# A change to a kernel

A Trainium2 kernel in Tile for eight cores. Each change is traced through the code before it is run; then its result is given, and at the end why.

## The inputs

From the reference program:

~~~python
D_MODEL = 2048
BATCH = 1
SEQ = 256
DEPTH = 2
CHUNK = 64
N_MIXERS = 2
N_A = (DEPTH + N_MIXERS - 1) // N_MIXERS
N_B = DEPTH // N_MIXERS
A_HEADS = 16
A_HEAD_DIM = D_MODEL // A_HEADS
A_LEFT_CHUNKS = 8
A_PAD = A_LEFT_CHUNKS * CHUNK
A_BAND = (A_LEFT_CHUNKS + 1) * CHUNK
A_REL_CLIP = 128
B_HEADS = 8
B_QK_DIM = D_MODEL // (2 * B_HEADS)
B_V_DIM = 2 * B_QK_DIM
Q_BLOCK = 128
T5_BUCKETS = 32
T5_MAX_DIST = 128
D_FF = 4 * D_MODEL
EPS = 1e-6
NEG_INF = -1e30
kernel_name = "hybrid_chunkband_diffattn_sqrelu_trunk"
_drawn_inputs = setup_float32
def setup_float32(seed: int = 0) -> dict:
    key = jax.random.key(0)
    ks = jax.random.split(key, 12)
    f32 = jnp.float32
    x = jax.random.normal(ks[0], (BATCH, SEQ, D_MODEL), f32)
    norm_g = 1.0 + 0.05 * jax.random.normal(ks[1], (DEPTH, 4, D_MODEL), f32)
    a_w_qkv = jax.random.normal(ks[2], (N_A, D_MODEL, 3 * D_MODEL), f32) * D_MODEL ** -0.5
    a_w_o = jax.random.normal(ks[3], (N_A, D_MODEL, D_MODEL), f32) * D_MODEL ** -0.5
    a_rel_bias = 0.5 * jax.random.normal(ks[4], (N_A, 2 * A_REL_CLIP + 1, A_HEADS), f32)
    b_w_qkv = jax.random.normal(ks[5], (N_B, D_MODEL, 3 * D_MODEL), f32) * D_MODEL ** -0.5
    b_w_o = jax.random.normal(ks[6], (N_B, D_MODEL, D_MODEL), f32) * D_MODEL ** -0.5
    b_lambda = 0.1 * jax.random.normal(ks[7], (N_B, 4, B_QK_DIM), f32)
    b_subln_g = 1.0 + 0.05 * jax.random.normal(ks[8], (N_B, B_V_DIM), f32)
    t5_bias = 0.5 * jax.random.normal(ks[9], (T5_BUCKETS, B_HEADS), f32)
    w_up = jax.random.normal(ks[10], (DEPTH, D_MODEL, D_FF), f32) * D_MODEL ** -0.5
    w_down = jax.random.normal(ks[11], (DEPTH, D_FF, D_MODEL), f32) * D_FF ** -0.5
    return {"x": x, "norm_g": norm_g, "a_w_qkv": a_w_qkv, "a_w_o": a_w_o,
            "a_rel_bias": a_rel_bias, "b_w_qkv": b_w_qkv, "b_w_o": b_w_o,
            "b_lambda": b_lambda, "b_subln_g": b_subln_g, "t5_bias": t5_bias,
            "w_up": w_up, "w_down": w_down}
def setup_float32(seed=0):
    import zlib
    import numpy as np
    out = dict(_drawn_inputs(seed))
    spreads = {}
    factors = {}
    for name, (base, spread) in spreads.items():
        noise = np.random.default_rng([zlib.crc32(name.encode()), seed]).standard_normal(out[name].shape)
        drawn = base * np.exp(spread * noise) if base else spread * noise
        out[name] = jnp.asarray(drawn.astype(out[name].dtype))
    for name, factor in factors.items():
        out[name] = (out[name] * factor).astype(out[name].dtype)
    return out
def setup_inputs():
    return {k: jnp.asarray(v).astype(jnp.bfloat16) for k, v in setup_float32(0).items()}
~~~

## The kernel

This version passes the check below.

~~~python
import math
import numpy as np
import concourse.bass as bass
from concourse import mybir
from concourse.masks import make_identity
F32 = mybir.dt.float32
BF = mybir.dt.bfloat16
ALU = mybir.AluOpType
ACT = mybir.ActivationFunctionType
AX = mybir.AxisListType
D = 2048
EPS = 1e-6
NEG = -1e30
GROUPS = [list(range(8))]
ALL = ("core_a", "core_b", "hbm")
T5_RUNS = [(0, 165, 15), (165, 192, 14), (192, 210, 13), (210, 224, 12), (224, 233, 11),
           (233, 240, 10), (240, 244, 9), (244, 248, 8), (248, 249, 7), (249, 250, 6),
           (250, 251, 5), (251, 252, 4), (252, 253, 3), (253, 254, 2), (254, 255, 1),
           (255, 256, 0), (256, 257, 17), (257, 258, 18), (258, 259, 19), (259, 260, 20),
           (260, 261, 21), (261, 262, 22), (262, 263, 23), (263, 267, 24), (267, 271, 25),
           (271, 278, 26), (278, 287, 27), (287, 301, 28), (301, 319, 29), (319, 346, 30),
           (346, 383, 31)]
def input_shard_spec():
    return {
        "a_w_o": (None, ALL, None),
        "b_w_o": (None, ALL, None),
        "a_rel_bias": (None, None, ALL),
        "t5_bias": (None, ALL),
        "w_up": (None, None, ALL),
        "w_down": (None, ALL, None),
    }
def kernel(tc, ins, outs):
    nc = tc.nc
    from contextlib import ExitStack
    with ExitStack() as es:
        _body(tc, nc, ins, outs, es)
def _body(tc, nc, ins, outs, es):
    out = outs[0]
    const = es.enter_context(tc.sbuf_pool(name="const", bufs=1))
    wpool = es.enter_context(tc.sbuf_pool(name="wts", bufs=1))
    work = es.enter_context(tc.sbuf_pool(name="work", bufs=2))
    dram = es.enter_context(tc.tile_pool(name="dram", bufs=1, space=bass.MemoryType.DRAM))
    psb = es.enter_context(tc.psum_pool(name="psb", bufs=4))
    psa = es.enter_context(tc.psum_pool(name="psa", bufs=2))
    psn = es.enter_context(tc.psum_pool(name="psn", bufs=2))
    nc.scalar.preload_act_table_set("natural_log_exp_and_others")
    xs = [work.tile([128, D], BF, tag="po", name=f"x_{h}") for h in range(2)]
    nc.sync.dma_start(out=xs[0][:, 0:1024], in_=ins["x"][0, 0:128, 0:1024])
    g_raw = const.tile([128, 128], BF, name="g_raw")
    nc.scalar.dma_start(out=g_raw[:], in_=ins["norm_g"].rearrange("l i (c p) -> (l i c) p", p=128))
    nc.scalar.dma_start(out=xs[0][:, 1024:2048], in_=ins["x"][0, 0:128, 1024:2048])
    rb = const.tile([1, 257, 2], BF, name="rb")
    nc.scalar.dma_start(out=rb[:], in_=ins["a_rel_bias"][:, :, :])
    pid = nc.sync.partition_id()
    inflight = []
    moved = [0]
    T_LOAD = 11.5
    def wload(dst, src, depth):
        i = nc.sync.dma_start(out=dst, in_=src)
        if len(inflight) >= depth:
            tc.add_manual_dep(i.ins, inflight[-depth].ins.name,
                              mybir.DependencyInfo(mybir.DependencyClass.Sync, mybir.DependencyReason.DATA),
                              reason="pace weight loads")
        inflight.append(i)
        moved[0] += 1
    def avail():
        return T_LOAD + 0.82 * moved[0] + 0.9
    wq, wv, wo, wu, wd, at = {}, {}, {}, {}, {}, {}
    x16 = []
    def load_attn(layer, depth):
        nm = "a" if layer == 0 else "b"
        src = ins[f"{nm}_w_qkv"][0].rearrange("(c p) (j n) -> p c j n", p=128, j=3)
        wq[layer], wv[layer] = [], []
        for i in range(4):
            t = wpool.tile([128, 4, 2, 256], BF, tag="wq", bufs=8, name=f"wq{layer}_{i}")
            for j in range(2):
                wload(t[:, :, j, :], src[:, 4 * i:4 * i + 4, j, bass.ds(pid * 256, 256)], depth)
            wq[layer].append(t)
            at["q", layer, i] = avail()
            if (layer, i) == (0, 2):
                nc.sync.dma_start(out=xs[1][:], in_=ins["x"][0, 128:256, :])
                moved[0] += 2
        for i in range(4):
            t = wpool.tile([128, 4, 256], BF, tag="wv", bufs=8, name=f"wv{layer}_{i}")
            wload(t[:], src[:, 4 * i:4 * i + 4, 2, bass.ds(pid * 256, 256)], depth)
            wv[layer].append(t)
            at["v", layer, i] = avail()
        for h in range(2 if layer == 0 else 0):
            t = work.tile([128, 256], BF, tag="x16", bufs=2, name=f"x16_{h}")
            nc.sync.dma_start(out=t[:], in_=ins["x"][0, bass.ds(pid * 16 + 128 * h, 16), :].rearrange(
                "t (b f) -> (t b) f", b=8))
            x16.append(t)
        t = wpool.tile([128, 2, D], BF, tag="wo", bufs=2, name=f"wo{layer}")
        for n in range(2):
            for k in range(2):
                wload(t[:, k, n * 1024:(n + 1) * 1024],
                      ins[f"{nm}_w_o"][0, k * 128:(k + 1) * 128, n * 1024:(n + 1) * 1024], depth)
        wo[layer] = t
        at["o", layer] = avail()
    def load_up(layer, i, depth):
        src = ins["w_up"][layer].rearrange("(c p) n -> p c n", p=128)
        t = wpool.tile([128, 16, 256], BF, tag="wm", bufs=8, name=f"wu{layer}_{i}")
        for j in range(4):
            wload(t[:, 4 * j:4 * j + 4, :], src[:, 4 * j:4 * j + 4, i * 256:(i + 1) * 256], depth)
        wu[layer, i] = t
        at["u", layer, i] = avail()
    def load_down(layer, i, depth):
        src = ins["w_down"][layer].rearrange("(k p) n -> p k n", p=128)
        t = wpool.tile([128, 8, 512], BF, tag="wm", bufs=8, name=f"wd{layer}_{i}")
        for j in range(4):
            wload(t[:, 2 * j:2 * j + 2, :], src[:, 2 * j:2 * j + 2, i * 512:(i + 1) * 512], depth)
        wd[layer, i] = t
        at["d", layer, i] = avail()
    load_attn(0, 5)
    idb = const.tile([128, 128], BF, name="idb")
    make_identity(nc, idb[:])
    flip = const.tile([128, 128], BF, name="flip")
    nc.gpsimd.memset(flip[:], 0.0)
    nc.gpsimd.affine_select(out=flip[:], in_=flip[:], compare_op=ALU.not_equal, fill=1.0,
                            base=-127, pattern=[[1, 128]], channel_multiplier=1)
    ones = const.tile([128, 128], BF, name="ones")
    nc.vector.memset(ones[:], 1.0 / D)
    onec = const.tile([128, 1], BF, name="onec")
    nc.vector.memset(onec[:], 1.0 / 256)
    one128 = const.tile([128, 128], F32, name="one128")
    nc.vector.memset(one128[:], 1.0)
    def gb(l, i):
        return gT[:, 4 * l + i, :].unsqueeze(2).broadcast_to([128, 16, 16])
    def bt(r):
        return r[:].unsqueeze(1).broadcast_to([128, 16, 16])
    epsc = const.tile([128, 1], F32, name="epsc")
    nc.vector.memset(epsc[:], EPS)
    def rsqrt(r, st):
        nc.scalar.activation(r, st, ACT.Ln, bias=epsc[:])
        nc.scalar.activation(r, r, ACT.Exp, scale=-0.5)
    sel8 = const.tile([128, 8, 128], BF, name="sel8")
    nc.vector.memset(sel8[:], 0.0)
    wz = const.tile([128, 512], BF, name="wz")
    nc.vector.memset(wz[:], 0.0)
    def keep_warm(n):
        for k in range(n):
            pw = psb.tile([128, 512], F32, tag="b", name="pw")
            nc.tensor.matmul(pw[:], lhsT=wz[:, 0:128], rhs=wz[:], start=True, stop=True)
    keep_warm(5)
    gp = psn.tile([128, 128], BF, tag="n", name="gp")
    nc.tensor.transpose(gp[:], g_raw[:], idb[:])
    gT = const.tile([128, 8, 16], F32, name="gT")
    nc.vector.tensor_copy(gT[:].rearrange("p a c -> p (a c)"), gp[:])
    def behind(i, j):
        tc.add_manual_dep(i.ins, j.ins.name,
                          mybir.DependencyInfo(mybir.DependencyClass.NoSync, mybir.DependencyReason.DATA),
                          reason="order")
    order = {}
    def first_norm(h):
        x = xs[h]
        yield (0.0, 0.0, 0, 9.5 + 9.0 * h)
        ya = [work.tile([128, 8, 128], BF, tag="ag", bufs=6, name="y0") for _ in range(2)]
        ss = work.tile([128, 2], F32, tag="ss", name="ss")
        for q in range(4):
            yield (0.26, 0.0, 0, 11.4 + 8.8 * h + 0.6 * (q // 2))
            pt = psb.tile([128, 4, 128], BF, tag="b", name="px")
            for k in range(4):
                c = 4 * q + k
                nc.tensor.transpose(pt[:, k, :], x[:, c * 128:(c + 1) * 128], idb[:])
            s = slice(4 * (q % 2), 4 * (q % 2) + 4)
            if q != 1:
                order["y0", h] = nc.vector.tensor_tensor(
                    out=ya[q // 2][:, s, :], in0=pt[:],
                    in1=gT[:, 0, 4 * q:4 * q + 4].unsqueeze(2).broadcast_to([128, 4, 128]), op=ALU.mult)
            else:
                for k in range(4):
                    i = nc.scalar.activation(ya[0][:, 4 + k, :], pt[:, k, :], ACT.Copy, scale=gT[:, 0, 4 + k:5 + k])
        for j in range(2):
            junk = work.tile([128, 1024], BF, tag="xn", bufs=1, name="junk")
            k = nc.scalar.activation(junk[:], x[:, j * 1024:(j + 1) * 1024], ACT.Square, accum_out=ss[:, j:j + 1])
            if j == 0:
                behind(k, i)
        r = work.tile([128, 1], F32, tag="r0", name="r0")
        nc.vector.tensor_tensor(out=r[:], in0=ss[:, 0:1], in1=ss[:, 1:2], op=ALU.add)
        nc.scalar.activation(r[:], r[:], ACT.Ln, bias=epsc[:], scale=1.0 / D)
        nc.scalar.activation(r[:], r[:], ACT.Exp, scale=-0.5)
        dg = work.tile([128, 128], F32, tag="dg", bufs=1, name="dg")
        nc.vector.tensor_scalar(dg[:], idb[:], r[:], None, op0=ALU.mult)
        R = work.tile([128, 8, 16], F32, tag="R", bufs=4, name="R")
        spawn(5 + h, spread(dg, R, h))
        return (lambda c: ya[c // 8][:, c % 8, :]), R
    def spread(dg, R, h):
        yield (0.3, 0.0, 0, 16.5 + 9.5 * h)
        pr = psn.tile([128, 128], F32, tag="n", name="pr")
        nc.tensor.matmul(pr[:], lhsT=one128[:], rhs=dg[:], start=True, stop=True)
        nc.vector.tensor_copy(R[:].rearrange("p r t -> p (r t)"), pr[:])
    res, msq, U = [None] * 2, [None] * 2, [None] * 2
    def residual(h):
        yield (0.13, 0.0, 2.6, 26.0 + 1.5 * h)
        px = psn.tile([128, 2, 16, 8], BF, tag="n", name="px16")
        for e in range(2):
            nc.tensor.transpose(px[:, e].rearrange("p t b -> p (t b)"), x16[h][:, e * 128:(e + 1) * 128], idb[:])
        t = const.tile([128, 16, 16], F32, name=f"res{h}")
        nc.vector.tensor_copy(t[:].rearrange("p (b e) t -> p e t b", e=2), px[:])
        res[h] = t
        sq = work.tile([128, 16, 16], BF, tag="sq", bufs=1, name="sq")
        nc.vector.tensor_tensor(out=sq[:], in0=t[:], in1=t[:], op=ALU.mult)
        yield (0.42, 1.2, 2.6, 0)
        st = psn.tile([128, 16], F32, tag="n", name="st0")
        for c in range(16):
            nc.tensor.matmul(st[:], lhsT=ones[:], rhs=sq[:, c, :], start=(c == 0), stop=(c == 15))
        m = const.tile([128, 3, 16], F32, name=f"msq{h}")
        nc.vector.tensor_copy(m[:, 2, :], st[:])
        msq[h] = m
        set_u(h, 0, 2)
    def set_u(h, l, i):
        u = const.tile([128, 16, 16], F32, name=f"U{h}_{l}_{i}", tag=f"U{h}")
        nc.vector.tensor_tensor(out=u[:], in0=res[h][:], in1=gb(l, i), op=ALU.mult)
        U[h] = u
    def gather(src, r, h):
        dst = [work.tile([128, 8, 8, 16], BF, tag="ag", bufs=6, name="ag") for _ in range(2)]
        R = work.tile([128, 8, 16], F32, tag="R", bufs=4, name="R")
        with tc.collective(replica_groups=GROUPS, shared_outs=[d[:] for d in dst] + [R[:]], sems=3,
                           stream=f"g{h}") as cc:
            n = [cc.remote_dma_broadcast_einops(
                dst[j][:].rearrange("p r c t -> p r (c t)"), src[j][:].rearrange("p c t -> p (c t)"),
                remote_sem=cc.sems[j], repeat="R p f -> S p R f") for j in range(2)]
            n.append(cc.remote_dma_broadcast_einops(R[:], r[:], remote_sem=cc.sems[2], repeat="R p f -> S p R f"))
            for j, d in enumerate(dst + [R]):
                cc.wait_inc(cc.sems[j], n[j], acquire=[d[:]], expected_ns=2000)
        return (lambda c: dst[c // 8][:, :, c % 8, :]), R
    def exchange(po, h):
        dst = [work.tile([128, 1536], BF, tag="rxa", name="rxa"), work.tile([128, 512], BF, tag="rxb", name="rxb")]
        with tc.collective(replica_groups=GROUPS, shared_outs=[d[:] for d in dst], sems=2, stream=f"a{h}") as cc:
            n = [0, 0]
            for lo, hi in ((0, 1024), (1024, 1536), (1536, 2048)):
                j, off = (1, 1536) if lo == 1536 else (0, 0)
                n[j] += cc.remote_dma_broadcast_einops(
                    dst[j][:, lo - off:hi - off], po[:, lo:hi],
                    remote_sem=cc.sems[j], rearrange="R (S t) f -> S (R t) f")
            for j in range(2):
                cc.wait_inc(cc.sems[j], n[j], acquire=[dst[j][:]], expected_ns=2000)
        return dst
    def add_norm(rx, h, l, gi, nxt, after, lat):
        yst = psn.tile([128, 19, 16], F32, tag="n", name="y")
        y, st = yst[:, 0:16, :], yst[:, 16:19, :]
        yg = work.tile([128, 16, 16], F32, tag="yg", name="yg")
        S = work.tile([128, 3, 16, 16], BF, tag="S", name="S")
        V = work.tile([128, 16, 16], F32, tag="V", name="V")
        for j, (a, b) in enumerate(((0, 12), (12, 16))):
            s = slice(a, b)
            shape = [128, b - a, 16]
            yield (0.028 * (b - a), lat if j == 0 else 2.1 - lat / 3, 0, 0)
            for c in range(a, b):
                nc.tensor.matmul(y[:, c, :], lhsT=rx[j][:, (c - a) * 128:(c - a + 1) * 128], rhs=sel[:],
                                 start=True, stop=True)
            nc.scalar.activation(S[:, 0, s, :], y[:, s, :], ACT.Square)
            nc.vector.tensor_tensor(out=yg[:, s, :], in0=y[:, s, :],
                                    in1=gT[:, 4 * l + gi, s].unsqueeze(2).broadcast_to(shape), op=ALU.mult)
            if nxt:
                nc.vector.scalar_tensor_tensor(out=S[:, 1, s, :], in0=res[h][:, s, :], scalar=2.0, in1=yg[:, s, :],
                                               op0=ALU.mult, op1=ALU.mult)
                nc.vector.tensor_tensor(out=S[:, 2, s, :], in0=yg[:, s, :], in1=yg[:, s, :], op=ALU.mult)
                nc.vector.tensor_tensor(out=V[:, s, :], in0=yg[:, s, :],
                                        in1=gT[:, 4 * nxt[0] + nxt[1], s].unsqueeze(2).broadcast_to(shape),
                                        op=ALU.mult)
        yield (0.42, 1.2, 0, 0)
        for c in range(16):
            nc.tensor.matmul(st[:, 0:3, :], lhsT=ones[:], rhs=S[:, :, c, :], start=(c == 0), stop=(c == 15))
        r1 = work.tile([128, 2, 16], F32, tag="r1", name="r1")
        nc.scalar.activation(r1[:, 1, :], st[:, 0, :], ACT.Ln, bias=epsc[:])
        nc.scalar.activation(r1[:, 0, :], r1[:, 1, :], ACT.Exp, scale=-0.5)
        r1b = r1[:, 0, :].unsqueeze(1).broadcast_to([128, 16, 16])
        out_y = None
        if nxt:
            nc.scalar.activation(r1[:, 1, :], r1[:, 1, :], ACT.Exp, scale=-1.0)
            m = msq[h]
            m1 = nc.vector.tensor_tensor(out=m[:, 0:2, :], in0=st[:, 1:3, :], in1=r1[:], op=ALU.mult)
            q = work.tile([128, 16], F32, tag="q", name="q")
            nc.vector.tensor_reduce(out=q[:], in_=m[:].rearrange("p k t -> p t k"), axis=AX.X, op=ALU.add)
            last = nc.vector.tensor_scalar(m[:, 2, :], q[:], 0.0, None, op0=ALU.max)
            r2 = work.tile([128, 16], F32, tag="r2", name="r2")
            rsqrt(r2[:], m[:, 2, :])
            behind(m1, nc.vector.tensor_tensor(out=V[:], in0=V[:], in1=r1b, op=ALU.mult))
            hg = []
            for j in range(2):
                t = work.tile([128, 8, 16], BF, tag="hg", bufs=4, name="hg")
                s = slice(8 * j, 8 * j + 8)
                nc.vector.tensor_tensor(out=t[:], in0=V[:, s, :], in1=U[h][:, s, :], op=ALU.add)
                hg.append(t)
            out_y = gather(hg, r2, h)
        def update():
            i = nc.vector.tensor_tensor(out=yg[:], in0=yg[:], in1=r1b, op=ALU.mult)
            if nxt:
                behind(i, last)
            nc.vector.tensor_tensor(out=res[h][:], in0=res[h][:], in1=yg[:], op=ALU.add)
            if after:
                set_u(h, *after)
        return out_y, update
    use = {}
    def used(kind, l, i):
        use[kind, l, i] = use.get((kind, l, i), 0) + 1
        if l == 0 and use[kind, l, i] == 2:
            (load_up if kind == "u" else load_down)(1, i, 3)
    for i in range(4):
        load_up(0, i, 4)
    for i in range(4):
        load_down(0, i, 3)
    load_attn(1, 3)
    kT = [const.tile([128, 2, 256], BF, name=f"kT{l}") for l in range(2)]
    vv = [const.tile([128, 2, 256], BF, name=f"vv{l}") for l in range(2)]
    def qk(y, l, h, lat, update):
        yT, R = y
        pq = psb.tile([128, 4, 128], F32, tag="b", name="pq")
        for c in range(16):
            if c == 8 and l:
                update()
            yield (0.27, lat if c == 0 else 0.3 if c == 8 and l else 0.0, 3, at["q", l, c // 4] if l == 0 else 0)
            for m in range(4):
                nc.tensor.matmul(pq[:, m, :], lhsT=wq[l][c // 4][:, c % 4, m // 2, (m % 2) * 128:(m % 2 + 1) * 128],
                                 rhs=yT(c), start=(c == 0 and m == 0), stop=(c == 15 and m == 3),
                                 skip_group_check=True)
        qT = work.tile([128, 2, 128], BF, tag="qT", name="qT")
        rt = R[:].rearrange("p r t -> p (r t)")
        for m in range(2):
            nc.vector.scalar_tensor_tensor(out=qT[:, m, :], in0=pq[:, m, :], scalar=128 ** -0.5, in1=rt,
                                           op0=ALU.mult, op1=ALU.mult)
            nc.vector.tensor_tensor(out=kT[l][:, m, h * 128:(h + 1) * 128], in0=pq[:, 2 + m, :], in1=rt, op=ALU.mult)
        spawn(7 + 2 * l + h, values(y, l, h))
        return qT
    def values(y, l, h):
        yT, R = y
        pv = psb.tile([128, 2, 128], F32, tag="b", name="pv")
        for c in range(16):
            if c % 2 == 0:
                yield (0.27, 0.0, 2.5, at["v", l, c // 4] if l == 0 else 0)
            for m in range(2):
                nc.tensor.matmul(pv[:, m, :], lhsT=wv[l][c // 4][:, c % 4, m * 128:(m + 1) * 128],
                                 rhs=yT(c), start=(c == 0 and m == 0), stop=(c == 15 and m == 1),
                                 skip_group_check=True)
        vT = work.tile([128, 2, 128], BF, tag="vT", name="vT")
        nc.vector.tensor_tensor(out=vT[:], in0=pv[:],
                                in1=R[:].rearrange("p r t -> p (r t)").unsqueeze(1).broadcast_to([128, 2, 128]),
                                op=ALU.mult)
        yield (0.13, 1.0, 1, 0)
        pt = psa.tile([128, 256], BF, tag="a", name="vt")
        for m in range(2):
            nc.tensor.transpose(pt[:, m * 128:(m + 1) * 128], vT[:, m, :], idb[:])
        nc.scalar.activation(vv[l][:, h, :], pt[:], ACT.Copy)
    def softmax(qT, l, h):
        nk = 128 * (h + 1)
        ps = psa.tile([128, 2, 256], F32, tag="a", name="ps")
        yield (0.3 + 0.2 * h, 1.3, 1, 0)
        for m in range(2):
            mm = [(flip[:], tb[:, m if l == 0 else 2, 256 - nk:]), (qT[:, m, :], kT[l][:, m, :nk])]
            for i, (a, b) in enumerate(mm[::-1] if (l, h) == (0, 0) else mm):
                nc.tensor.matmul(ps[:, m, :nk], lhsT=a, rhs=b, start=(i == 0), stop=(i == 1))
        nm = work.tile([128, 2], F32, tag="nm", name="nm")
        p = work.tile([128, 2, 256], BF, tag="p", name="p")
        sm = work.tile([128, 2], F32, tag="sm", name="sm")
        ri = work.tile([128, 2], F32, tag="ri", name="ri")
        for m in range(2):
            nc.vector.tensor_reduce(out=nm[:, m:m + 1], in_=ps[:, m, :nk], axis=AX.X, op=ALU.max, negate=True)
            nc.scalar.activation(p[:, m, :nk], ps[:, m, :nk], ACT.Exp, bias=nm[:, m:m + 1],
                                 accum_out=sm[:, m:m + 1])
        for m in range(2):
            nc.vector.reciprocal(ri[:, m:m + 1], sm[:, m:m + 1])
        return p, ri, nk
    def attn_a(qT, l, h):
        p, ri, nk = yield from softmax(qT, l, h)
        for m in range(2):
            nc.vector.tensor_scalar(p[:, m, :nk], p[:, m, :nk], ri[:, m:m + 1], None, op0=ALU.mult)
        pT = work.tile([128, 2, 2, 128], BF, tag="pT", name="pT")
        pt = psa.tile([128, 2, 2, 128], BF, tag="a", name="pt")
        for m in range(2):
            yield (0.07 * (h + 1), 2.2 + 0.5 * h if m == 0 else 0.7, 1, 0)
            for k in range(h + 1):
                nc.tensor.transpose(pt[:, m, k, :], p[:, m, k * 128:(k + 1) * 128], idb[:])
            if m == 0:
                nc.vector.tensor_copy(pT[:, m, :h + 1, :], pt[:, m, :h + 1, :])
            else:
                nc.scalar.activation(pT[:, m, :h + 1, :], pt[:, m, :h + 1, :], ACT.Copy)
        po = psa.tile([128, 2, 128], F32, tag="a", name="po")
        oT = work.tile([128, 2, 128], BF, tag="oT", name="oT")
        yield (0.14 * (h + 1), 0.75, 1, 0, 7 + h)
        for m in range(2):
            for k in range(h + 1):
                nc.tensor.matmul(po[:, m, :], lhsT=vv[l][:, k, m * 128:(m + 1) * 128], rhs=pT[:, m, k, :],
                                 start=(k == 0), stop=(k == h))
        nc.scalar.activation(oT[:], po[:], ACT.Copy)
        return oT, None
    def attn_b(qT, l, h):
        p, ri, nk = yield from softmax(qT, l, h)
        c1 = work.tile([128, 1], F32, tag="c1", name="c1")
        nc.vector.tensor_tensor(out=c1[:], in0=ri[:, 1:2], in1=lamn[:], op=ALU.mult)
        nc.vector.tensor_scalar(p[:, 1, :nk], p[:, 1, :nk], c1[:], None, op0=ALU.mult)
        a = work.tile([128, 256], BF, tag="pa", name="a")
        nc.vector.scalar_tensor_tensor(out=a[:, :nk], in0=p[:, 0, :nk], scalar=ri[:, 0:1], in1=p[:, 1, :nk],
                                       op0=ALU.mult, op1=ALU.add)
        yield (0.07 * (h + 1), 3.0 + 0.6 * h, 1, 0)
        pt = psa.tile([128, 2, 128], BF, tag="a", name="pt")
        for k in range(h + 1):
            nc.tensor.transpose(pt[:, k, :], a[:, k * 128:(k + 1) * 128], idb[:])
        pT = work.tile([128, 2, 128], BF, tag="pT", name="pT")
        nc.vector.tensor_copy(pT[:, :h + 1, :], pt[:, :h + 1, :])
        yield (0.14 * (h + 1), 0.75, 1, 0, 9 + h)
        po = psa.tile([128, 2, 128], F32, tag="a", name="po")
        for e in range(2):
            for k in range(h + 1):
                nc.tensor.matmul(po[:, e, :], lhsT=vv[l][:, k, e * 128:(e + 1) * 128], rhs=pT[:, k, :],
                                 start=(k == 0), stop=(k == h))
        oT = work.tile([128, 2, 128], BF, tag="oT", name="oT")
        nc.vector.tensor_scalar(oT[:, 0, :], po[:, 0, :], sg[:, 0:1], None, op0=ALU.mult)
        nc.scalar.activation(oT[:, 1, :], po[:, 1, :], ACT.Copy, scale=sg[:, 1:2])
        sq = work.tile([128, 2, 128], BF, tag="osq", name="osq")
        nc.scalar.activation(sq[:], po[:], ACT.Square)
        def scale():
            st = psa.tile([128, 1], F32, tag="a", name="ost")
            for e in range(2):
                nc.tensor.matmul(st[:], lhsT=sq[:, e, :], rhs=onec[:], start=(e == 0), stop=(e == 1))
            r = work.tile([128, 1], F32, tag="or", name="or")
            rsqrt(r[:], st[:])
            return r
        return oT, scale
    def rows_out(lhs, w, nk, scale, l, h, lat, prio, nb):
        po = work.tile([128, D], BF, tag="po", name="po_s")
        for n, (lo, hi) in enumerate(((0, 512), (512, 1024), (1024, 1536), (1536, 1792), (1792, 2048))):
            pp = psb.tile([128, hi - lo], F32, tag="b", name="pp")
            nt = lo // 512
            for k in range(nk):
                if k % 2 == 0:
                    yield (0.53 * (hi - lo) / 512, lat if (n, k) == (0, 0) else 0.0, prio, nb(nt))
                nc.tensor.matmul(pp[:], lhsT=lhs(k), rhs=w(k, nt)[:, lo - nt * 512:hi - nt * 512],
                                 start=(k == 0), stop=(k == nk - 1))
            if n == 0 and scale is not None:
                scale = scale()
            if nk == 8 and n != 3:
                used("d", l, nt)
            if n % 2 == 1:
                nc.scalar.activation(po[:, lo:hi], pp[:], ACT.Copy, scale=1.0 if scale is None else scale[:])
            elif scale is None:
                nc.vector.tensor_copy(po[:, lo:hi], pp[:])
            else:
                nc.vector.tensor_scalar(po[:, lo:hi], pp[:], scale[:], None, op0=ALU.mult)
        return exchange(po, h)
    LAT_AG = 4.3
    def up(y, l, h, update):
        yT, R = y
        hT = work.tile([128, 8, 128], BF, tag="hT", name="hT")
        for b in range(4):
            pu = psb.tile([128, 2, 128], F32, tag="b", name="pu")
            for m in range(2):
                for c in range(16):
                    if c % 8 == 0:
                        if (b, m) == (1, 0) and c == 0:
                            update()
                            if l == 1:
                                spawn(11 + h, res_rows(h))
                        yield (0.53, LAT_AG if (b, m, c) == (0, 0, 0) else 0.25 if (b, m, c) == (0, 0, 8) else 0.0, 3, at["u", l, b] if l == 0 else 0)
                    nc.tensor.matmul(pu[:, m, :], lhsT=wu[l, b][:, c, m * 128:(m + 1) * 128],
                                     rhs=yT(c), start=(c == 0), stop=(c == 15))
            used("u", l, b)
            t = work.tile([128, 2, 128], F32, tag="relu", name="relu")
            nc.vector.scalar_tensor_tensor(
                out=t[:], in0=pu[:], scalar=0.0,
                in1=R[:].rearrange("p r t -> p (r t)").unsqueeze(1).broadcast_to([128, 2, 128]),
                op0=ALU.max, op1=ALU.mult)
            nc.scalar.activation(hT[:, 2 * b:2 * b + 2, :], t[:], ACT.Square)
        return hT
    same = const.tile([128, 128], F32, name="same")
    idf = const.tile([128, 128], F32, name="idf")
    g_rows = const.tile([128, 256], BF, name="g_rows")
    def rows_tables():
        yield (0.0, 0.0, 2.6, 88.0)
        flat = sel8[:].rearrange("p b j -> p (b j)")
        nc.vector.tensor_copy(bass.AP(flat.tensor, flat.offset, [list(flat.ap[0]), [129, 8], [8, 16]]),
                              sel[:].unsqueeze(1).broadcast_to([128, 8, 16]))
        nc.vector.tensor_copy(idf[:], idb[:])
        w = const.tile([128, 16], F32, name="same_w")
        nc.vector.tensor_reduce(out=w[:], in_=idb[:].rearrange("p (t b) -> p t b", b=8), axis=AX.X, op=ALU.add)
        nc.vector.tensor_scalar(same[:].rearrange("p (t b) -> p t b", b=8), w[:].unsqueeze(2).broadcast_to([128, 16, 8]),
                                1.0 / D, None, op0=ALU.mult)
        gx = work.tile([128, 2, 16, 8], BF, tag="sq", bufs=1, name="gx")
        nc.vector.tensor_copy(gx[:], gT[:, 7, :].rearrange("p (b e) -> p e b", e=2).unsqueeze(2).broadcast_to(
            [128, 2, 16, 8]))
        yield (0.14, 1.0, 2.6, 0)
        pg = psb.tile([128, 2, 128], BF, tag="b", name="pg")
        for e in range(2):
            nc.tensor.transpose(pg[:, e, :], gx[:, e].rearrange("p t b -> p (t b)"), idb[:])
        nc.vector.tensor_copy(g_rows[:], pg[:].rearrange("p e f -> p (e f)"))
    def res_rows(h):
        rx = work.tile([128, 2, 16, 8], F32, tag="yg", name="resx")
        nc.vector.tensor_copy(rx[:], res[h][:].rearrange("p (b e) t -> p e t b", e=2))
        yield (0.5, 0.6, 2.6, 0)
        pr = psb.tile([128, 2, 128], F32, tag="b", name="prr")
        for e in range(2):
            nc.tensor.transpose(pr[:, e, :], rx[:, e].rearrange("p t b -> p (t b)"), idf[:])
        t = work.tile([128, 256], F32, tag="V", name="res_rows")
        nc.vector.tensor_copy(t[:], pr[:].rearrange("p e f -> p (e f)"))
        res_rows_t[h] = t
    res_rows_t = [None] * 2
    def finish(rx, h, lat):
        y = psn.tile([128, 260], F32, tag="n", name="yf")
        for j, (a, b) in enumerate(((0, 6), (6, 8))):
            yield (0.14 * (b - a), lat if j == 0 else 2.1 - lat / 3, 0, 0)
            for k in range(a, b):
                nc.tensor.matmul(y[:, 0:256], lhsT=sel8[:, k, :], rhs=rx[j][:, (k - a) * 256:(k - a + 1) * 256],
                                 start=(k == 0), stop=(k == 7))
        ss = work.tile([128, 1], F32, tag="ss1", name="ss1")
        junk = work.tile([128, 256], BF, tag="sq", bufs=1, name="junk1")
        nc.scalar.activation(junk[:], y[:, 0:256], ACT.Square, accum_out=ss[:])
        yg = work.tile([128, 256], F32, tag="yg", name="ygf")
        nc.vector.tensor_tensor(out=yg[:], in0=y[:, 0:256], in1=g_rows[:], op=ALU.mult)
        yield (0.1, 0.7, 0, 0)
        nc.tensor.matmul(y[:, 256:257], lhsT=same[:], rhs=ss[:], start=True, stop=True)
        r = work.tile([128, 1], F32, tag="or", name="rf")
        rsqrt(r[:], y[:, 256:257])
        fin = work.tile([128, 256], BF, tag="fin", name="fin")
        nc.vector.scalar_tensor_tensor(out=fin[:], in0=yg[:], scalar=r[:], in1=res_rows_t[h][:], op0=ALU.mult, op1=ALU.add)
        o = work.tile([128, 8, 256], BF, tag="po", name="o")
        with tc.collective(replica_groups=GROUPS, shared_outs=[o[:]], sems=1, stream=f"g{h}") as cc:
            n = cc.remote_dma_broadcast_einops(o[:], fin[:], remote_sem=cc.sems[0], repeat="R p f -> S p R f")
            cc.wait_inc(cc.sems[0], n, acquire=[o[:]], expected_ns=2000)
        nc.sync.dma_start(
            out=out[0, h * 128:(h + 1) * 128, :].rearrange("(R t) (b f) -> (t b) R f", R=8, b=8), in_=o[:])
    def half(h):
        yT = yield from first_norm(h)
        update = None
        for l in range(2):
            qT = yield from qk(yT, l, h, LAT_AG if l else 0.8, update)
            oT, r = yield from (attn_a if l == 0 else attn_b)(qT, l, h)
            rx = yield from rows_out(lambda k: oT[:, k, :], lambda k, n: wo[l][:, k, n * 512:(n + 1) * 512],
                                     2, r, l, h, 0.66, 2, lambda n: at["o", l] if l == 0 else 0)
            yT, update = yield from add_norm(rx, h, l, 1, (l, 2), (1, 0) if l == 0 else None, 2.8)
            hT = yield from up(yT, l, h, update)
            rx = yield from rows_out(lambda k: hT[:, k, :], lambda k, n: wd[l, n][:, k, :],
                                     8, None, l, h, 0.0, 3, lambda n: at["d", l, n] if l == 0 else 0)
            if l == 0:
                yT, update = yield from add_norm(rx, h, l, 3, (1, 0), (1, 2), 0.6)
        yield from finish(rx, h, 0.6)
    NE = 384
    hot_np = np.zeros((32, NE), np.float32)
    for a, b, k in T5_RUNS:
        hot_np[k, a:b] = 1.0
    hot_d = nc.inline_tensor(hot_np, name="t5_hot")
    hot = const.tile([32, NE], BF, name="hot")
    nc.gpsimd.dma_start(hot[:], hot_d[:])
    t5 = const.tile([32, 1], BF, name="t5")
    nc.gpsimd.dma_start(out=t5[:], in_=ins["t5_bias"][:, :])
    lam_init = 0.8 - 0.6 * math.exp(-0.3)
    lm = const.tile([1, 4, 128], BF, name="lm")
    nc.gpsimd.dma_start(out=lm[:], in_=ins["b_lambda"][0:1, :, :])
    sg_raw = const.tile([2, 128], BF, name="sg_raw")
    nc.gpsimd.dma_start(out=sg_raw[:], in_=ins["b_subln_g"].rearrange("o (e p) -> (o e) p", p=128))
    ea = work.tile([1, 3, NE], BF, tag="rxa", name="ea")
    nc.vector.memset(ea[:], 0.0)
    def toeplitz(a, b):
        for i in range(a, b):
            e = ea[:, i, :]
            nc.gpsimd.dma_start(out=tb[:, i, :], in_=bass.AP(e.tensor, e.offset, [list(e.ap[0]), [1, 128], [1, 256]]))
        nc.gpsimd.memset(tb[64:128, a:b, 192:256], NEG)
    sel = const.tile([128, 16], BF, name="sel")
    tb = const.tile([128, 3, 256], BF, name="tb")
    lamn = const.tile([128, 1], F32, name="lamn")
    sg = const.tile([128, 2], F32, name="sg")
    def tables():
        yield (0.0, 0, 1, 14.0)
        behind(nc.vector.tensor_copy(ea[:, 0:2, 0:128], rb[:, 0:1, :].rearrange("o j i -> o i j").broadcast_to([1, 2, 128])),
               order["y0", 0])
        nc.vector.tensor_copy(ea[:, 0:2, 128:383], rb[:, 1:256, :].rearrange("o j i -> o i j"))
        toeplitz(0, 2)
        yield (0.3, 0, 1, 17.0)
        pe = psa.tile([1, NE], F32, tag="a", name="pe")
        nc.tensor.matmul(pe[:], lhsT=t5[:], rhs=hot[:], start=True, stop=True)
        nc.vector.tensor_copy(ea[:, 2, :], pe[:])
        toeplitz(2, 3)
        yield (0.0, 0, 1, 27.0)
        selw = const.tile([128, 16], F32, name="selw")
        behind(nc.vector.tensor_reduce(out=selw[:], in_=idb[:].rearrange("p (r t) -> p t r", r=8), axis=AX.X,
                                       op=ALU.add), order["y0", 1])
        nc.vector.tensor_copy(sel[:], selw[:])
        yield (0.0, 0, 1, 58.0)
        lp = const.tile([1, 2, 128], F32, name="lp")
        behind(nc.vector.tensor_tensor(out=lp[:], in0=lm[:, 0::2, :], in1=lm[:, 1::2, :], op=ALU.mult), order["y0", 1])
        ls = const.tile([1, 2], F32, name="ls")
        nc.vector.tensor_reduce(out=ls[:], in_=lp[:], axis=AX.X, op=ALU.add)
        le = const.tile([1, 2], F32, name="le")
        nc.scalar.activation(le[:], ls[:], ACT.Exp)
        lneg = const.tile([1, 1], F32, name="lneg")
        nc.vector.scalar_tensor_tensor(out=lneg[:], in0=le[:, 1:2], scalar=-lam_init, in1=le[:, 0:1],
                                       op0=ALU.add, op1=ALU.subtract)
        yield (0.2, 1.5, 1, 0)
        plam = psa.tile([128, 1], F32, tag="a", name="plam")
        nc.tensor.matmul(plam[:], lhsT=one128[0:1, :], rhs=lneg[:], start=True, stop=True)
        nc.vector.tensor_copy(lamn[:], plam[:])
        yield (0.1, 0, 1, 0)
        psg = psa.tile([128, 2], BF, tag="a", name="psg")
        nc.tensor.transpose(psg[:], sg_raw[:], idb[:2, :2])
        nc.vector.tensor_scalar(sg[:], psg[:], 1.0 - lam_init, None, op0=ALU.mult)
    with tc.manual_schedule(engines={mybir.EngineType.PE}):
        now = 9.5
        live = {0: half(0), 1: half(1), 2: residual(0), 3: residual(1), 4: tables(), 13: rows_tables()}
        head, stage = {}, dict.fromkeys(live, 0)
        def advance(g):
            try:
                cost, lat, prio, nb, *dep = next(live[g])
                stage[g] += g in head and prio != head[g][2]
                head[g] = (max(now + lat, nb), cost, prio, dep)
            except StopIteration:
                del live[g]
        def spawn(g, gen):
            live[g] = gen
            stage[g] = 0
            advance(g)
        for g in list(live):
            advance(g)
        while live:
            free = [g for g in live if not any(d in live for d in head[g][3])]
            wait = min(head[g][0] for g in free) - now
            if wait > 0.9 and now > 30:
                keep_warm(min(8, int(wait * 2.0)))
            now = max(now, now + wait)
            g = min((g for g in free if head[g][0] <= now), key=lambda g: (head[g][2], stage[g], g))
            now += head[g][1]
            advance(g)
~~~

## The check

Each version is built for the chip and then run in the instruction-level simulator with its race detector on. The run must end, and the outputs must be finite and agree with the reference within bounds. A version can fail by a data race, a semaphore race, a deadlock, NaN or inf, wrong values, a read of memory that it has not written, or a refusal by the build. The simulator fills memory that was never written with NaN and refuses most reads of bytes that still belong to an earlier tile. Tile gives a tile its slot at its first write; tiles of one tag take their slots in the order in which the code first writes them, while other ready work may be reordered; a deadlock over slots is found when the kernel is built.

## Change 1, to the kernel above

~~~diff
--- before.py
+++ after.py
@@ -592,7 +592,7 @@
         psg = psa.tile([128, 2], BF, tag="a", name="psg")
         nc.tensor.transpose(psg[:], sg_raw[:], idb[:2, :2])
         nc.vector.tensor_scalar(sg[:], psg[:], 1.0 - lam_init, None, op0=ALU.mult)
-    with tc.manual_schedule(engines={mybir.EngineType.PE}):
+    with tc.manual_schedule(engines={mybir.EngineType.PE, mybir.EngineType.DVE, mybir.EngineType.Activation}):
         now = 9.5
         live = {0: half(0), 1: half(1), 2: residual(0), 3: residual(1), 4: tables(), 13: rows_tables()}
         head, stage = {}, dict.fromkeys(live, 0)
~~~

### Trace

1. The diff has one hunk. `with tc.manual_schedule(engines={mybir.EngineType.PE}):` becomes a set of PE, DVE and Activation. No buffer, bank, tag, shape, index or semaphore count is altered. What changes is who orders the VectorE and ScalarE instructions traced inside the block: the emission order of the generators now, the scheduler's choice before. Instructions before the block, such as `make_identity` and `keep_warm(5)`, are outside it.

2. Operands and reads. No instruction is added and no name is moved. `tb`, `sel`, `lamn` and `sg` are still written in `tables()`, and `same` and `g_rows` in `rows_tables()`. `now`, `wait` and `head` come from constants, so the Python emission sequence is the same. Can legality or a shape fail anew? No: every instruction's operands are unchanged.

3. Question: can fixed order on DVE and ACT contradict a data dependency? A read-after-write edge points from a later traced instruction to an earlier one. For the first trip, `first_norm(0)` traces the transposes, then `order["y0", h]`, then the Square, then the adds for `r`. For a middle trip, `softmax` traces `tensor_reduce`, then Exp, then `reciprocal`. For the last, `finish` traces Square, `yg`, the `same` matmul, `rsqrt`, `fin`. All of these go backward, so emission order satisfies them.

4. The remaining constraints are the hand-drawn edges through `behind(i, j)`, which calls `tc.add_manual_dep(i.ins, j.ins.name, ...)`. The direction comes from `wload`: `tc.add_manual_dep(i.ins, inflight[-depth].ins.name, ...)` with "pace weight loads", where the new load waits for the older one. So the first argument follows the second. A NoSync edge orders issue.

5. Each `behind` is tested for whether its second argument is traced first.
 - `behind(k, i)` in `first_norm`: `i` is the q = 1 ACT copy with k = 3, and `k` is the later Square. Backward, closes.
 - `tables()`: the copy into `ea` follows `order["y0", 0]`. The later two follow `order["y0", 1]`. The names must already be in the dictionary or Python would raise a KeyError, so these are backward too.
 - `update()`: `behind(i, last)`, with `last` made in `add_norm` before the closure is returned. Backward, closes.
 - `behind(m1, nc.vector.tensor_tensor(out=V[:], in0=V[:], in1=r1b, op=ALU.mult))`: the second argument is created inside this call, long after `m1`.

6. That last one in detail. DVE emission in `add_norm` with `nxt` set runs: `m1` (writes `m[:, 0:2, :]`), the `tensor_reduce` into `q`, `last` (max into `m[:, 2, :]`), then the multiply of `V` by `r1b`. The edge says `m1` issues after the `V` multiply. Both are `nc.vector` instructions.

7. Does a free scheduler satisfy it? The `V` multiply reads `V` and `r1[:, 0, :]`, written by the first Exp. It reads nothing of `m`, `q` or `r2`. It can therefore be hoisted above `m1`, and before the change DVE was not in the set, so the edge did useful work: the multiply runs while ACT computes the second Exp.

8. With DVE in the set, queue order puts `m1` before `last` before the `V` multiply, while the manual edge puts the `V` multiply before `m1`. This is a two-instruction cycle: `m1` cannot be scheduled until the multiply is, and the multiply's turn on DVE never arrives while `m1` heads the order. No semaphore or slot choice can break it.

9. Is the line reached? `half(0)` calls `add_norm(rx, h, l, 1, (l, 2), ...)` at l = 0, so `nxt` = (0, 2) is true. It recurs for the second norm of layer 0 and for layer 1, on both halves: six instances, each certain.

10. Other places. Interleaved generators share `psb` with 4 slots, `psa` with 2 and `psn` with 2, and fixed DVE and ACT order could add slot waits. This is possible but not needed for the finding. PSUM conflicts stay covered by the tile dependencies, which fixed order does not remove.

11. Forecast: the first fault is the order cycle at `behind(m1, ...)`, found while the build schedules the block, certain on every schedule if the manual order is the traced order. What remains uncertain is only how `manual_schedule` treats a NoSync edge that points forward; the Trainium skill does not say. A deadlock is expected.

Verdict before the run: it deadlocks (chance of passing: 8 in 100).

### Result

The version deadlocked.

~~~text
concourse.bass_interp.DeadlockException: Deadlock detected!
Tile wu1_0_1202 (needed by I-1203, InstDMACopy from kernel.py::59) is waiting for a slot of tag 'wm' of pool 'wts' (bufs=8); all of that tag's slots are held by wd0_0_211, wd0_1_216, wd0_2_221, wd0_3_226, wu0_0_191, wu0_1_196, wu0_2_201, wu0_3_206.
If the tiles on a line above must be live at the same time, raise bufs= for their tag or give some of them another tag.
Core 0, ins I-785, InstTensorTensor from kernel.py::273 deadlocked waiting for instruction I-792, InstTensorTensor from kernel.py::279 to start in instruction I-785
Core 0, ins I-787, InstTensorReduce from kernel.py::275 deadlocked waiting for instruction I-785, InstTensorTensor from kernel.py::273 to complete in instruction I-787
Core 0, ins I-788, InstTensorScalarPtr from kernel.py::276 deadlocked waiting for instruction I-787, InstTensorReduce from kernel.py::275 to complete in instruction I-788
Core 0, ins I-790, InstActivation from kernel.py::134 deadlocked waiting for instruction I-788, InstTensorScalarPtr from kernel.py::276 to complete in instruction I-790
Core 0, ins I-791, InstActivation from kernel.py::135 deadlocked waiting for instruction I-790, InstActivation from kernel.py::134 to complete in instruction I-791
Core 0, ins I-792, InstTensorTensor from kernel.py::279 deadlocked waiting for instruction I-788, InstTensorScalarPtr from kernel.py::276 to start in instruction I-792
Core 0, ins I-794, InstTensorTensor from kernel.py::284 deadlocked waiting for instruction I-792, InstTensorTensor from kernel.py::279 to complete in instruction I-794
Core 0, ins I-796, InstTensorTensor from kernel.py::284 deadlocked waiting for instruction I-792, InstTensorTensor from kernel.py::279 to complete in instruction I-796
Core 0, ins I-796, InstTensorTensor from kernel.py::284 deadlocked waiting for instruction I-794, InstTensorTensor from kernel.py::284 to start in instruction I-796
[cut]
~~~

## Trying a fix

Step 8 found it: I-785 at line 273 is `m1`, waiting for I-792 at line 279, the `V` multiply, to start; I-792 waits for the start of I-788, `last` at line 276. The repair traces the multiply before `m1` and keeps the edge. The other `behind` calls already point backward.

~~~diff
--- before.py
+++ after.py
@@ -271,5 +271,7 @@
             nc.scalar.activation(r1[:, 1, :], r1[:, 1, :], ACT.Exp, scale=-1.0)
             m = msq[h]
+            vm = nc.vector.tensor_tensor(out=V[:], in0=V[:], in1=r1b, op=ALU.mult)
             m1 = nc.vector.tensor_tensor(out=m[:, 0:2, :], in0=st[:, 1:3, :], in1=r1[:], op=ALU.mult)
+            behind(m1, vm)
             q = work.tile([128, 16], F32, tag="q", name="q")
             nc.vector.tensor_reduce(out=q[:], in_=m[:].rearrange("p k t -> p t k"), axis=AX.X, op=ALU.add)
@@ -277,5 +279,4 @@
             r2 = work.tile([128, 16], F32, tag="r2", name="r2")
             rsqrt(r2[:], m[:, 2, :])
-            behind(m1, nc.vector.tensor_tensor(out=V[:], in0=V[:], in1=r1b, op=ALU.mult))
             hg = []
             for j in range(2):
~~~

The multiply reads only `V` and the first Exp's result, so it can precede `m1` with no value changed, and the edge then agrees with traced order. A hidden slot cycle is the risk. The tag `sq` has one slot, and `residual(1)` writes it before the matmuls of `residual(0)` are traced; by the constants only one `qk` step of PE lies between, with its inputs ready. No tile is added. Chance of passing: 85 in 100.

The patched version passed the check.

The run confirms that tracing the `V` multiply before `m1` removes the deadlock with all three engines in the set; the patched version was not run on a chip. The patch cures the fault and gives up no part of the change. The kept edge now repeats the traced order. The run does not test the forecast's count of one `qk` step by itself; it shows only that no slot cycle on `sq` stops the build. No other printed `behind` needs mending.

## Why change 1 failed

The deciding rule comes from the code and the message: a NoSync edge that makes an instruction wait for a later-traced one on the same engine contradicts a fixed traced order on that engine. Before the change the same lines stood, but DVE was outside the set, so the scheduler was free to put the multiply first. The `wm` line is likely a consequence, since the run passed with the weight loads untouched.

On a chip. The build stops while the instructions are being ordered, so no program exists and nothing reaches a chip.

The trace in hindsight. The forecast of a deadlock was right. Steps 5 to 8 decided it by testing the direction of each `behind` and finding the single forward one. Step 8's "two-instruction cycle" is too short for what was printed: the ring has four instructions, because the multiply waits on its predecessor in the traced order, `last`, and that one depends on `m1` through `q`. Step 9's six instances recount correctly: three `add_norm` calls with `nxt` on each of two halves. The result settles step 11's doubt: a forward NoSync edge is enforced, not ignored. Step 10 left slot waits open; a `wm` wait is printed, but the ring does not pass through it, and the patched version passed with no buffer count changed.

To carry over. When an engine is added to a manual schedule, check every hand-drawn order edge on that engine: one that makes an instruction wait for a later-traced one of the same engine closes a cycle with the fixed order.
